# A change to a kernel

A Trainium2 kernel in Tile for eight cores. Each change is traced through the code before it is run; then its result is given, and at the end why.

## The inputs

From the reference program:

~~~python
D_MODEL = 1024
BATCH = 1
SEQ = 256
DEPTH = 2
GRID_W = 64
CTX_LEN = 256
F_GROUPS = 4
F_DIM = 64
F_WIDTH = F_GROUPS * F_DIM
A_HEADS = 4
A_DH = 64
A_DV = 2 * A_DH
A_QK_WIDTH = A_HEADS * 2 * A_DH
A_WIDTH = A_HEADS * A_DV
Q_BLOCK = 128
ROPE_BASE = 10000.0
G_GROUPS = 4
G_DIM = 64
G_WIDTH = G_GROUPS * G_DIM
CHUNK = 128
MIX_WIDTH = F_WIDTH + A_WIDTH + G_WIDTH
IN_COLS = F_WIDTH + 2 * A_QK_WIDTH + A_WIDTH + 2 * G_WIDTH
COL_SPLITS = [F_WIDTH, F_WIDTH + A_QK_WIDTH, F_WIDTH + 2 * A_QK_WIDTH, F_WIDTH + 2 * A_QK_WIDTH + A_WIDTH]
N_EXPERTS = 16
N_EXPERT_GROUPS = 4
EXPERTS_PER_GROUP = N_EXPERTS // N_EXPERT_GROUPS
TOP_K = 2
D_EXPERT = 512
LN_EPS = 1e-5
RMS_EPS = 1e-5
DEEPNORM_ALPHA = (2 * DEPTH) ** 0.25
DEEPNORM_BETA = (8 * DEPTH) ** -0.25
kernel_name = "hybrid_fourier_diffattn_sgu_moe_dit"
_drawn_inputs = setup_float32
def setup_float32(seed: int = 0) -> dict:
    key = jax.random.key(0)
    ks = jax.random.split(key, 22)
    D = D_MODEL
    f32 = jnp.float32
    def nrm(k, shape, scale):
        return jax.random.normal(k, shape, f32) * scale
    return {
        "x": nrm(ks[0], (BATCH, SEQ, D), 1.0),
        "c": nrm(ks[1], (BATCH, D), 1.0),
        "ctx": nrm(ks[2], (BATCH, CTX_LEN, D), 1.0),
        "c_ctx": nrm(ks[3], (D,), 1.0),
        "w_ada": nrm(ks[4], (DEPTH, D, 6 * D), 0.5 * D ** -0.5),
        "b_ada": nrm(ks[5], (DEPTH, 6 * D), 0.02),
        "w_in": nrm(ks[6], (DEPTH, D, IN_COLS), D ** -0.5),
        "w_fourier": nrm(ks[7], (DEPTH, F_GROUPS, F_DIM, F_DIM), F_DIM ** -0.5),
        "diff_lambda": nrm(ks[8], (DEPTH, 4, A_DH), 0.1),
        "diff_subln": 1.0 + nrm(ks[9], (DEPTH, A_DV), 0.02),
        "sgu_ln_g": 1.0 + nrm(ks[10], (DEPTH, G_WIDTH), 0.02),
        "sgu_ln_b": nrm(ks[11], (DEPTH, G_WIDTH), 0.02),
        "sgu_w": nrm(ks[12], (DEPTH, G_GROUPS, CHUNK, CHUNK), CHUNK ** -0.5),
        "sgu_b": 1.0 + nrm(ks[13], (DEPTH, G_GROUPS, CHUNK), 0.02),
        "w_out": nrm(ks[14], (DEPTH, MIX_WIDTH, D), DEEPNORM_BETA * MIX_WIDTH ** -0.5),
        "ln_g": 1.0 + nrm(ks[15], (DEPTH, 2, D), 0.02),
        "ln_b": nrm(ks[16], (DEPTH, 2, D), 0.02),
        "w_router": nrm(ks[17], (D, N_EXPERTS), D ** -0.5),
        "router_bias": nrm(ks[18], (N_EXPERTS,), 0.01),
        "moe_w1": nrm(ks[19], (DEPTH, N_EXPERTS, D, D_EXPERT), D ** -0.5),
        "moe_w3": nrm(ks[20], (DEPTH, N_EXPERTS, D, D_EXPERT), D ** -0.5),
        "moe_w2": nrm(ks[21], (DEPTH, N_EXPERTS, D_EXPERT, D), DEEPNORM_BETA * D_EXPERT ** -0.5),
    }
def setup_float32(seed=0):
    import zlib
    import numpy as np
    out = dict(_drawn_inputs(seed))
    spreads = {}
    factors = {'b_ada': 2.833,
     'diff_lambda': 8.0,
     'diff_subln': 25.701,
     'sgu_ln_g': 44.147,
     'sgu_ln_b': 36.405,
     'sgu_b': 38.259}
    for name, (base, spread) in spreads.items():
        noise = np.random.default_rng([zlib.crc32(name.encode()), seed]).standard_normal(out[name].shape)
        drawn = base * np.exp(spread * noise) if base else spread * noise
        out[name] = jnp.asarray(drawn.astype(out[name].dtype))
    for name, factor in factors.items():
        out[name] = (out[name] * factor).astype(out[name].dtype)
    return out
def setup_inputs():
    return {k: jnp.asarray(v).astype(jnp.bfloat16) for k, v in setup_float32(0).items()}
~~~

## The kernel

This version passes the check below. Parts that the changes do not touch are left out, as marked.

~~~python
import math
import numpy as np
import ml_dtypes
from concourse import mybir
import concourse.bass as bass
F32 = mybir.dt.float32
BF = mybir.dt.bfloat16
A = mybir.AluOpType
AF = mybir.ActivationFunctionType
X = mybir.AxisListType.X
GROUPS = [list(range(8))]
ALPHA = 4.0 ** 0.25
LN_EPS = 1e-5
RMS_EPS = 1e-5
OVERFLOW = True
SHARD = ("core_a", "core_b", "hbm")
def input_shard_spec():
    return {
        "w_ada": (None, None, SHARD),
        "b_ada": (None, SHARD),
        "moe_w1": (None, SHARD, None, None),
        "moe_w3": (None, SHARD, None, None),
        "moe_w2": (None, SHARD, None, None),
    }
def _consts():
    bf = ml_dtypes.bfloat16
    ident = np.eye(128, dtype=np.float32)
    rot = np.zeros((128, 128), np.float32)
    for c in range(2):
        for a in range(2):
            for i in range(16):
# ... lines 32 to 34 left out
                rot[b0, b1] = 1.0
    on1024 = np.full((128, 128), 1.0 / 1024, np.float32)
    on128 = np.full((128, 128), 1.0 / 128, np.float32)
    one = np.ones((128, 128), np.float32)
    k = np.arange(64)
    ang = 2 * np.pi * ((k[:, None] * k[None, :]) % 64) / 64
    cc = np.zeros((128, 128), np.float32)
    cc[:64, :64] = np.cos(ang) / 128
    cc[:64, 64:] = -np.sin(ang) / 128
    pack = np.concatenate([ident, rot, on1024, on128, one, cc], 1).astype(bf)
    t = np.arange(256)
    ang = 2 * np.pi * ((t[:, None] * t[None, :]) % 256) / 256
    d4 = np.stack([np.cos(ang), np.sin(ang)], 0).reshape(2, 2, 128, 2, 128)
    dft = d4.transpose(3, 2, 0, 1, 4).reshape(2, 128, 512).astype(bf)
    inv = 10000.0 ** (-np.arange(0, 32, 2, dtype=np.float64) / 32)
    row = np.repeat(np.arange(4), 64)
    col = np.tile(np.arange(64), 4)
    cs = np.zeros((128, 2, 256), np.float32)
    for c in range(2):
        for a in range(2):
            pos = row if a == 0 else col
            for b in range(2):
                for i in range(16):
                    p = c * 64 + a * 32 + b * 16 + i
                    cs[p, 0] = np.cos(pos * inv[i])
                    cs[p, 1] = np.sin(pos * inv[i])
    tab = np.zeros((2, 128, 768), np.float32)
    for s in range(2):
        tab[s, :, 0:512] = cs.reshape(128, 512)
        tab[s, :, 512:640] = cs[:, 0, s * 128:(s + 1) * 128] / 8
        tab[s, :, 640:768] = cs[:, 1, s * 128:(s + 1) * 128]
    disp = np.zeros((128, 5, 128), np.float32)
    p = np.arange(128)
    for i, T in enumerate((64, 32)):
        same = (p[:, None] // T) == (p[None, :] // T)
        disp[:, 2 * i] = same & (p[:, None] < p[None, :])
        disp[:, 2 * i + 1] = same
    disp[:, 4] = np.arange(128)[None, :]
    return pack, dft, tab, disp.reshape(128, 640).astype(bf)
def kernel(tc, ins, outs):
    nc = tc.nc
    V, S, G, P = nc.vector, nc.scalar, nc.gpsimd, nc.tensor
# ... lines 77 to 85 left out
    es = ExitStack()
    cp = es.enter_context(tc.sbuf_pool(name="const", bufs=1))
    wp = es.enter_context(tc.sbuf_pool(name="wts", bufs=1))
    ap = es.enter_context(tc.sbuf_pool(name="act", bufs=1))
    pp = es.enter_context(tc.psum_pool(name="ps", bufs=4))
    sp = es.enter_context(tc.psum_pool(name="pss", bufs=1))
    tp = es.enter_context(tc.psum_pool(name="pst", bufs=2))
    def dma(out, in_, gate=None, q=None):
        d = (q or nc.sync).dma_start(out=out, in_=in_)
        if gate is not None:
            tc.add_manual_dep(d.ins, gate.ins.name,
                              mybir.DependencyInfo(mybir.DependencyClass.Sync, mybir.DependencyReason.DATA),
                              reason="bulk load behind an exchange")
        return d
    def sdma(out, in_):
        return dma(out, in_, q=nc.scalar)
    def mm(out, lhsT, rhs, start, stop):
        return P.matmul(out, lhsT, rhs, start=start, stop=stop)
    def interleaved(items):
        o, w, r = items[0][:3]
        first = mm(o, w, r, True, False)
        with tc.issue_after(first.ins):
            for i, it in enumerate(items[1:]):
                mm(it[0], it[1], it[2], False, i == len(items) - 2)
    def bank(dt=F32):
        return pp.tile([128, 512], F32, name="bank")
    S.preload_act_table_set("natural_log_exp_and_others")
    epsc = cp.tile([128, 1], F32, name="epsc")
    V.memset(epsc[:], LN_EPS)
    pk = cp.tile([128, 768], BF, name="pk")
    crow = cp.tile([16, 128], BF, name="crow")
    rows = cp.tile([80, 128], BF, name="rows")
    dma(crow[0:8, :], ins["c"][0, :].rearrange("(a p) -> a p", p=128))
    sdma(crow[8:16, :], ins["c_ctx"][:].rearrange("(a p) -> a p", p=128))
    sdma(pk[:], pack_d[:, :])
    ident, rotT, on1024, on128, ones, cc = [pk[:, i * 128:(i + 1) * 128] for i in range(6)]
    def ada_load(l, gate=None):
        t = wp.tile([128, 8, 768], BF, name="wada")
        w = ins["w_ada"][l].rearrange("(a p) f -> p a f", p=128)
        for k in range(2):
            dma(t[:, k * 4:(k + 1) * 4], w[:, k * 4:(k + 1) * 4], gate)
        return t
    wada0 = ada_load(0)
    xr = ap.tile([128, 4, 1024], BF, name="xr", tag="b8", bufs=4)
    dma(xr[:, 0:2, :], ins["x"][0].rearrange("(c p) d -> p c d", p=128))
    dma(xr[:, 2:4, :], ins["ctx"][0].rearrange("(c p) d -> p c d", p=128))
    def win_load(l):
        t = wp.tile([128, 8, 832], BF, name="win")
        w = ins["w_in"][l].rearrange("(a p) f -> p a f", p=128)
        def keys(gate=None):
            dma(t[:, :, 192:320], w[:, :, bass.ds(768 + hh * 128, 128)], gate)
        def rest(gate=None):
            dma(t[:, :, 64:192], w[:, :, bass.ds(256 + hh * 128, 128)], gate)
            dma(t[:, :, 448:704], w[:, :, 2048:2304], gate)
            dma(t[:, :, 704:832], w[:, :, bass.ds(1792 + ss * 128, 128)], gate)
            dma(t[:, :, 320:448], w[:, :, bass.ds(1280 + hh * 128, 128)], gate)
            dma(t[:, :, 0:64], w[:, :, bass.ds(hh * 64, 64)], gate)
        return t, keys, rest
    win0, win0_keys, win0_rest = win_load(0)
    win0_keys()
    tab = cp.tile([128, 768], F32, name="tab")
    sdma(tab[:], tab_d[bass.ds(ss, 1), :, :].rearrange("o p f -> (o p) f"))
    cs = tab[:, 0:512].rearrange("p (k t) -> p k t", k=2)
    csq = tab[:, 512:768].rearrange("p (k t) -> p k t", k=2)
    def gdma(out, in_):
        return dma(out, in_, q=nc.gpsimd)
    def late_dma(out, in_):
        return dma(out, in_, gate_ms[0])
    gdma(rows[0:12, :], ins["b_ada"][:, :].rearrange("l (a p) -> (l a) p", p=128))
    gdma(rows[12:44, :], ins["ln_g"][:, :, :].rearrange("l k (a p) -> (l k a) p", p=128))
    gdma(rows[44:76, :], ins["ln_b"][:, :, :].rearrange("l k (a p) -> (l k a) p", p=128))
    gdma(rows[76:78, :], ins["diff_subln"][:, :])
    def wout_load(l, gate):
        w = ins["w_out"][l]
        ta = wp.tile([128, 4, 1024], BF, name="woa")
        dma(ta[:], w[256:768, :].rearrange("(a p) f -> p a f", p=128), gate)
        ts = wp.tile([128, 2, 1024], BF, name="wos")
        dma(ts[:], w[768:1024, :].rearrange("(a p) f -> p a f", p=128), gate)
        tf = wp.tile([64, 4, 1024], BF, name="wof")
        dma(tf[:], w[0:256, :].rearrange("(a p) f -> p a f", p=64), gate)
        return ta, ts, tf
    def w1_load(l, e, gate):
        t = wp.tile([128, 8, 512], BF, name=f"w1_{e}")
        dma(t[:], ins["moe_w1"][l, e].rearrange("(a p) f -> p a f", p=128), gate)
        return t
    def w3_load(l, e, gate):
        t = wp.tile([128, 8, 512], BF, name=f"w3_{e}")
        dma(t[:], ins["moe_w3"][l, e].rearrange("(a p) f -> p a f", p=128), gate)
        return t
    def w2_load(l, e, gate):
        t = wp.tile([128, 4, 1024], BF, name=f"w2_{e}")
        dma(t[:], ins["moe_w2"][l, e].rearrange("(a p) f -> p a f", p=128), gate)
        return t
    def rsqrt(out, in_, eps):
        S.activation(out, in_, AF.Ln, bias=eps)
        S.activation(out, out, AF.Exp, scale=-0.5)
    tps = tp.tile([128, 512], BF, name="tps")
    P.transpose(tps[:, 0:16], crow[:, :], ident[0:16, 0:16])
    cT = cp.tile([128, 16], F32, name="cT")
    V.tensor_copy(cT[:], tps[:, 0:16])
    cth = cp.tile([128, 16], F32, name="cth")
    S.activation(cth[:], tps[:, 0:16], AF.Exp, scale=-1.0)
    V.tensor_scalar(cth[:], cth[:], 1.0, None, A.add)
    V.reciprocal(cth[:], cth[:])
    cact = cp.tile([128, 2, 8], BF, name="cact")
    V.tensor_tensor(cact[:].rearrange("p a b -> p (a b)"), cth[:], cT[:], A.mult)
    tps = tp.tile([128, 512], BF, name="tps")
    P.transpose(tps[:, 0:78], rows[0:78, :], ident[0:78, 0:78])
    prm = cp.tile([128, 80], F32, name="prm")
    V.tensor_copy(prm[:, 0:78], tps[:, 0:78])
    bada = prm[:, 0:12].rearrange("p (l a) -> p l a", l=2)
    lng = prm[:, 12:44].rearrange("p (l k a) -> p l k a", l=2, k=2)
    lnb = prm[:, 44:76].rearrange("p (l k a) -> p l k a", l=2, k=2)
    subl = cp.tile([128, 2], F32, name="subl")
# ... lines 200 to 203 left out
    def mods(l, wada):
        ps = bank()
        interleaved([(ps[:, i * 2:i * 2 + 2], wada[:, k, i * 128:(i + 1) * 128], cact[:, :, k], k == 7)
                     for kh in range(2) for i in range(6) for k in range(kh * 4, kh * 4 + 4)])
        ms = ap.tile([128, 6, 2], F32, name=f"ms{l}")
        gate_ms[0] = V.tensor_tensor(ms[:], ps[:, 0:12].rearrange("p (i s) -> p i s", s=2),
                        bada[:, l, :].unsqueeze(2).to_broadcast([128, 6, 2]), A.add)
        mr = ap.tile([128, 8, 12], F32, name=f"mr{l}")
        if l == 0:
            late_loads()
        with tc.collective(replica_groups=GROUPS, shared_outs=[mr[:]], sems=1) as c:
            inc = c.remote_dma_broadcast_einops(mr[:], ms[:].rearrange("p i s -> p (i s)"),
                                                remote_sem=c.sems[0], repeat="R p f -> S p R f")
            c.wait_inc(c.sems[0], inc, acquire=[mr[:]])
        return mr[:].rearrange("p r f -> p (r f)").rearrange("p (m a s) -> p m a s", m=6, s=2)
    wsr = cp.tile([128, 2, 2, 128], BF, name="wsr")
    bsb = cp.tile([128, 2, 128], BF, name="bsb")
    gln = cp.tile([128, 2, 2, 128], BF, name="gln")
    wf = cp.tile([64, 2, 64], BF, name="wf")
    dft = cp.tile([128, 2, 2, 128], BF, name="dft")
    dlr = cp.tile([128, 2, 4, 64], BF, name="dlr")
    wrb = cp.tile([128, 8, 16], BF, name="wrb")
    rbb = cp.tile([128, 16], BF, name="rbb")
    disp = cp.tile([128, 5, 128], BF, name="disp")
    def late_loads():
        win0_rest(gate_ms[0])
        for l in range(2):
            late_dma(wsr[:, l], ins["sgu_w"][l, bass.ds(ss * 2, 2), :, :].rearrange("g q p -> q g p"))
        late_dma(gln[:, :, 0, :], ins["sgu_ln_g"][:, bass.ds(ss * 128, 128)].unsqueeze(0).to_broadcast([128, 2, 128]))
        late_dma(gln[:, :, 1, :], ins["sgu_ln_b"][:, bass.ds(ss * 128, 128)].unsqueeze(0).to_broadcast([128, 2, 128]))
        for gg in range(2):
            late_dma(bsb[gg * 64:(gg + 1) * 64, :, :],
                 ins["sgu_b"][:, bass.ds(ss * 2 + gg, 1), :].rearrange("l o q -> o l q").to_broadcast([64, 2, 128]))
        late_dma(wf[:], ins["w_fourier"][:, bass.ds(hh, 1), :, :].rearrange("l o c d -> (o c) l d"))
        late_dma(dft[:].rearrange("p k t n -> p (k t n)"), dft_d[bass.ds(ss, 1), :, :].rearrange("o p f -> (o p) f"))
        late_dma(dlr[:].rearrange("p l k d -> p (l k d)"),
             ins["diff_lambda"][:, :, :].rearrange("l k d -> (l k d)").unsqueeze(0).to_broadcast([128, 512]))
        late_dma(wrb[:], ins["w_router"][:, :].rearrange("(a p) e -> p a e", p=128))
        late_dma(rbb[:], ins["router_bias"][:].unsqueeze(0).to_broadcast([128, 16]))
        late_dma(disp[:].rearrange("p a b -> p (a b)"), disp_d[:, :])
    md0 = mods(0, wada0)
    xT = ap.tile([128, 8, 512], BF, name="xT", tag="b8", bufs=4)
    for dt in range(8):
        tps = tp.tile([128, 512], BF, name="tps")
        for sc in range(4):
            P.transpose(tps[:, sc * 128:(sc + 1) * 128], xr[:, sc, dt * 128:(dt + 1) * 128], ident)
        if dt % 2:
            V.tensor_copy(xT[:, dt, :], tps[:])
        else:
            S.copy(xT[:, dt, :], tps[:])
    xown = ap.tile([128, 8, 64], F32, name="xown")
    G.tensor_copy(
        xown[:].rearrange("p a (s j) -> p a s j", s=4),
        xT[:].rearrange("p a (s t) -> p a s t", s=4)[:, :, :, bass.ds(pid * 16, 16)])
    def derive(l, md):
        s1 = ap.tile([128, 8, 2], F32, name=f"s1_{l}")
        V.tensor_scalar(s1[:], md[:, 1], 1.0, None, A.add)
        s2 = ap.tile([128, 8, 2], F32, name=f"s2_{l}")
        V.tensor_scalar(s2[:], md[:, 4], 1.0, None, A.add)
        a2 = ap.tile([128, 8, 2], F32, name=f"a2_{l}")
        V.tensor_tensor(a2[:], s2[:], lng[:, l, 0, :].unsqueeze(2).to_broadcast([128, 8, 2]), A.mult)
        b2 = ap.tile([128, 8, 2], F32, name=f"b2_{l}")
        V.tensor_tensor(b2[:], s2[:], lnb[:, l, 0, :].unsqueeze(2).to_broadcast([128, 8, 2]), A.mult)
        V.tensor_tensor(b2[:], b2[:], md[:, 3], A.add)
        return s1, a2, b2
    s1_0 = ap.tile([128, 8, 2], F32, name="s1x")
    gate_m = V.tensor_scalar(s1_0[:], md0[:, 1], 1.0, None, A.add)
# ... lines 271 to 273 left out
    hT = ap.tile([128, 8, 512], BF, name="hT", tag="b8", bufs=4)
    for dt in range(8):
        for st in range(2):
            o, i = hT[:, dt, st * 256:(st + 1) * 256], xT[:, dt, st * 256:(st + 1) * 256]
            if st == 1 and dt % 2 == 0:
                S.activation(o, i, AF.Identity, bias=sh0[:, dt, st:st + 1], scale=s1_0[:, dt, st:st + 1])
            else:
                (G if dt in (5, 7) and st == 1 else V).tensor_scalar(
                    o, i, s1_0[:, dt, st:st + 1], sh0[:, dt, st:st + 1], A.mult, A.add)
    _, a2_0, b2_0 = derive(0, md0)
    nlam = cp.tile([128, 2], F32, name="nlam")
    ccw = cp.tile([64, 2, 128], BF, name="ccw")
    wsT = cp.tile([128, 2, 2, 128], BF, name="wsT")
    wrf = cp.tile([128, 8, 16], F32, name="wrf")
    rbf = cp.tile([128, 16], F32, name="rbf")
    def late_prep():
        dl2 = cp.tile([128, 2, 2, 64], F32, name="dl2")
# ... lines 291 to 293 left out
        dls = cp.tile([128, 4], F32, name="dls")
        V.tensor_reduce(dls[:], dl2[:].rearrange("p l a d -> p (l a) d"), X, A.add)
        S.activation(dls[:], dls[:], AF.Exp)
        for l in range(2):
            li = 0.8 - 0.6 * math.exp(-0.3 * l)
# ... lines 299 to 302 left out
    def prep_l(l):
        ps = bank()
        for k in range(2):
            mm(ps[0:64, k * 64:(k + 1) * 64], cc[0:64, k * 64:(k + 1) * 64], wf[:, l, :], True, True)
        S.copy(ccw[:, l, :], ps[0:64, 0:128])
        tps = tp.tile([128, 512], BF, name="tps")
        for gg in range(2):
            P.transpose(tps[:, gg * 128:(gg + 1) * 128], wsr[:, l, gg, :], ident)
        S.copy(wsT[:, l].rearrange("p g q -> p (g q)"), tps[:, 0:256])
    def a2a(dst, src):
        with tc.collective(replica_groups=GROUPS, shared_outs=[dst], sems=1) as c:
            inc = c.remote_dma_broadcast_einops(dst, src, remote_sem=c.sems[0],
                                                rearrange="R p S f -> S p R f")
            c.wait_inc(c.sems[0], inc, acquire=[dst])
    def stage_a(l, win, hv, qsel, gsel, ns):
        fa = 16 * ns
        snd_a = ap.tile([128, 8, fa], BF, name=f"snda{l}", tag="snda")
        snd_s = ap.tile([128, 8, 16 + fa], BF, name=f"snds{l}", tag="snds")
        G.memset(snd_s[64:128, :, 16:16 + fa], 0.0)
        nq = 128 * ns
        kps = bank()
        for dt in range(8):
            kmm = mm(kps[:], win[:, dt, 192:320], hv(dt, 0, 4), dt == 0, dt == 7)
        kT = ap.tile([128, 512], BF, name="kT")
# ... lines 327 to 330 left out
        qT = ap.tile([128, 256], BF, name="qT")
# ... lines 332 to 340 left out
        t1 = ap.tile([128, 384], F32, name="rt1", tag="th", bufs=2)
        t2 = ap.tile([128, 384], F32, name="rt2", tag="th", bufs=2)
# ... lines 343 to 349 left out
        vb = ap.tile([128, 4, 128], BF, name="vb")
# ... lines 351 to 355 left out
        else:
            for dt in range(8):
                mm(vps[:], win[:, dt, 320:448], hv(dt, 0, 4), dt == 0, dt == 7)
            vT = ap.tile([128, 512], BF, name="vT")
            S.copy(vT[:], vps[:])
            tps = tp.tile([128, 512], BF, name="tps")
# ... lines 362 to 370 left out
        with tc.manual_schedule(engines={mybir.EngineType.PE}):
            pieces = []
            for st in range(ns):
                nk = 512 if st == 0 else 256
                k0 = 0 if st == 0 else 256
                eb = ap.tile([128, 2, 512], BF, name=f"e{st}", tag=f"at{st}")
                ls = ap.tile([128, 2], F32, name=f"ls{st}")
                es = []
                for c in range(2):
                    sps = sp.tile([128, 512], F32, name="sps", bufs=2)
                    mm(sps[:, 0:nk], qT[c * 64:(c + 1) * 64, st * 128:(st + 1) * 128],
                       kT[c * 64:(c + 1) * 64, k0:k0 + nk], True, True)
                    nm = ap.tile([128, 1], F32, name=f"nm{st}{c}")
# ... lines 384 to 391 left out
            g2 = ap.tile([128, 384], F32, name="g2", tag="hf")
# ... lines 393 to 397 left out
            fT = ap.tile([64, 512], BF, name="fT")
# ... lines 399 to 401 left out
            for st, (nk, k0, ls, es) in enumerate(pieces):
                V.reciprocal(ls[:], ls[:])
                V.tensor_tensor(ls[:, 1:2], ls[:, 1:2], nlam[:, l:l + 1], A.mult)
                dg = ap.tile([128, 2, 128], BF, name=f"dg{st}", tag="sdg", bufs=2)
# ... lines 406 to 412 left out
                aT = ap.tile([128, 4, 128], BF, name=f"aT{st}", tag=["u", "g3"][st], bufs=2)
                if st == 0:
# ... lines 415 to 419 left out
                    zb = ap.tile([128, 4, 128], BF, name="zb")
# ... lines 421 to 431 left out
            sq = ap.tile([128, 256], BF, name="osq")
# ... lines 433 to 439 left out
            bst = ap.tile([128, 6], F32, name="bst")
            V.bn_stats(bst[:], g2[:, 0:256])
            mv = ap.tile([128, 2], F32, name="mv")
            V.bn_aggr(mv[:], bst[:])
            rsqrt(mv[:, 1:2], mv[:, 1:2], epsc[:, 0:1])
            vn = ap.tile([128, 128], F32, name="vn")
            V.tensor_scalar(vn[:], g2[:, bass.ds(ss * 128, 128)], mv[:, 0:1], mv[:, 1:2], A.subtract, A.mult)
            V.tensor_tensor(vn[:], vn[:], gln[:, l, 0, :], A.mult)
            vnb = ap.tile([128, 128], BF, name="vnb")
            V.tensor_tensor(vnb[:], vn[:], gln[:, l, 1, :], A.add)
            mps = sp.tile([128, 512], F32, name="sps", bufs=2)
            mm(mps[:, 0:nq], on128, sq[:, 0:nq], True, True)
            rst = ap.tile([128, 256], F32, name="orst")
            rsqrt(rst[:, 0:nq], mps[:, 0:nq], epsc[:, 0:1])
            xps = sp.tile([128, 512], F32, name="sps", bufs=2)
# ... lines 455 to 464 left out
            mx = ap.tile([128, 128], F32, name="mx")
# ... lines 466 to 468 left out
        rcv_a = ap.tile([128, 8, fa], BF, name=f"rcva{l}", tag="rcva")
        a2a(rcv_a[:], snd_a[:])
        rcv_s = ap.tile([128, 8, 16 + fa], BF, name=f"rcvs{l}", tag="rcvs")
        a2a(rcv_s[:], snd_s[:])
        return rcv_s, rcv_a
    def bcm(t, T):
        return t.unsqueeze(1).to_broadcast([128, 8, T])
    def bct(t, T):
        return t.unsqueeze(2).to_broadcast([128, 8, T])
    def layernorm(z, T, nm):
        zz = ap.tile([128, 8, 2, T], BF, name="zz", tag="zz")
# ... lines 480 to 486 left out
        sq = ap.tile([128, T], F32, name="lsq", tag="lsq")
# ... lines 488 to 492 left out
        V.tensor_tensor(z[:], z[:], bcm(sq[:], T), A.mult)
    def affine_st(out, xn, a, b, T, ns, eng, tmp):
        n = T // ns
        v = lambda t: t.rearrange("p a (s t) -> p a s t", s=ns)
        c = lambda t: t[:, :, 0:ns].unsqueeze(3).to_broadcast([128, 8, ns, n])
        eng.tensor_tensor(v(tmp[:]), v(xn[:]), c(a), A.mult)
        eng.tensor_tensor(v(out[:]), v(tmp[:]), c(b), A.add)
    res_gate = [None]
    def resid(mmps, g, xo, T, ns, nm):
        n = T // ns
        z = ap.tile([128, 8, T], F32, name="z", tag="qz")
        for hf in range(2):
            hs = slice(hf * 4, hf * 4 + 4)
            zh = z[:, hs].rearrange("p a (s t) -> p a s t", s=ns)
            res_gate[0] = V.tensor_tensor(zh, mmps[:, hs].rearrange("p a (s t) -> p a s t", s=ns),
                                          g[:, hs, 0:ns].unsqueeze(3).to_broadcast([128, 4, ns, n]), A.mult)
            V.scalar_tensor_tensor(z[:, hs].rearrange("p a t -> p (a t)"), xo[:, hs].rearrange("p a t -> p (a t)"),
                                   ALPHA, z[:, hs].rearrange("p a t -> p (a t)"), A.mult, A.add)
        return z
    def stage_b(l, rcv, wout, xo, md, a2, b2, ns, after_mix):
        woa, wos, wof = wout
        T = 32 * ns
# ... lines 515 to 518 left out
        gate_x = G.tensor_copy(ap.tile([128, 1], BF, name="gx")[:], rcv_a[:, 0, 0:1])
        after_mix(gate_x)
        items = []
        for m in range(8):
            mc = slice(m * 128, (m + 1) * 128)
            for h in range(4):
                items.append((o[:, m, :], woa[:, h, mc],
                              rcv_a[:, 2 * h:2 * h + 2, :].rearrange("p c (s j) -> p s c j", j=16)))
        for m in range(8):
            mc = slice(m * 128, (m + 1) * 128)
            for g in range(4):
                items.append((o[:, m, :], wof[:, g, mc],
                              rcv_s[0:64, 2 * g:2 * g + 2, 16:16 + fa].rearrange("p c (s j) -> p s c j", j=16)))
            for q in range(2):
                items.append((o[:, m, :], wos[:, q, mc], rcv_s[:, q:2 * (2 * ns):2, 0:16]))
        interleaved(items)
        z = resid(o, md[:, 2], xo, T, ns, "b")
        layernorm(z, T, "b")
        tmp = ap.tile([128, 8, T], F32, name="tmpv", tag="tmpv")
        hf = ap.tile([128, 8, T], F32, name="hf", tag="hf")
        affine_st(hf, z, a2, b2, T, ns, V, tmp)
        nb = 128 // T
        per = 8 // nb
        W = per * 128
        hb = ap.tile([128, 8, T], BF, name=f"hb{l}", tag="hb")
        S.copy(hb[:, 0:4], hf[:, 0:4])
        S.copy(hb[:, 4:8], hf[:, 4:8])
        lps = bank()
        for dt in range(8):
            for b in range(nb):
                mm(lps[b * T:(b + 1) * T, 0:16], hf[:, dt, :], wrf[:, dt, :], dt == 0, dt == 7)
        tps = tp.tile([128, 512], BF, name="tps")
        for dt in range(8):
            b, k = dt // per, dt % per
            P.transpose(tps[b * T:(b + 1) * T, k * 128:(k + 1) * 128], hb[:, dt, :], ident, tile_position=(0, b * T))
        hts = ap.tile([128, W], BF, name=f"hts{l}", tag="hts")
        S.copy(hts[:], tps[:, 0:W])
        htok = ap.tile([128, 8, W], BF, name=f"htok{l}", tag="b8", bufs=4)
        with tc.collective(replica_groups=GROUPS, shared_outs=[htok[:]], sems=1) as c:
            inc = c.remote_dma_broadcast_einops(htok[:], hts[:], remote_sem=c.sems[0], repeat="R p f -> S p R f")
            c.wait_inc(c.sems[0], inc, acquire=[htok[:]])
        x1 = ap.tile([128, 8, T], F32, name=f"x1_{l}", tag="x1_")
        tg = ap.tile([128, 8, T], F32, name="tmpg", tag="tmpg")
        G.tensor_tensor(tg[:], z[:], bct(lng[:, l, 0, :], T), A.mult)
        G.tensor_tensor(x1[:], tg[:], bct(lnb[:, l, 0, :], T), A.add)
        sc = ap.tile([128, 16], F32, name="sc")
        S.activation(sc[:], lps[:, 0:16], AF.Exp, scale=-1.0)
        V.tensor_scalar(sc[:], sc[:], 1.0, None, A.add)
        V.reciprocal(sc[:], sc[:])
        sel = ap.tile([128, 16], F32, name="sel")
        V.tensor_tensor(sel[:], sc[:], rbf[:], A.add)
        sv = sel[:].rearrange("t (g b) -> t g b", b=2)
        hi = ap.tile([128, 8], F32, name="hi")
        sm = ap.tile([128, 8], F32, name="sm")
# ... lines 573 to 576 left out
        gs = ap.tile([128, 4], F32, name="gs")
        gs2 = ap.tile([128, 4], F32, name="gs2")
# ... lines 579 to 581 left out
        gm = ap.tile([128, 1], F32, name="gm")
# ... lines 583 to 587 left out
        t8 = ap.tile([128, 8], F32, name="t8")
        V.max(t8[:], sel[:])
        mk = ap.tile([128, 16], BF, name="mk")
        V.tensor_scalar(mk[:], sel[:], t8[:, 1:2], None, A.is_ge)
        nmk = ap.tile([128, 16], F32, name="nmk")
        V.tensor_scalar(nmk[:], sel[:], t8[:, 1:2], 10000.0, A.is_lt, A.mult)
        pps = bank()
        ci = 2 * (2 - ns)
        mm(pps[:, 0:16], disp[:, ci, :], mk[:], True, True)
        mm(pps[:, 16:32], disp[:, ci + 1, :], mk[:], True, True)
        gsel = ap.tile([128, 16], F32, name="gsel")
        V.tensor_tensor(gsel[:], mk[:], sc[:], A.mult)
        V.tensor_reduce(gm[:], gsel[:], X, A.add)
        V.reciprocal(gm[:], gm[:])
        gsd = ap.tile([128, 8, 6], F32, name=f"gsd{l}", tag="gsd")
# ... lines 603 to 606 left out
        a2a(grs[l][:, 1:9, :], gsd[:])
        return htok, x1, grs[l]
    def stage_c(l, htok, gr, wts, ns, mid=None):
        T = 32 * ns
        N = 8 * T
        nb = 128 // T
        per = 8 // nb
        iota = disp[:, 4, :]
        V.tensor_tensor(pads[0][:, 8:16, :], gr[:, 1:9, 4:6], gr[:, 0:8, 4:6], A.add)
        V.tensor_tensor(pads[1][:, 8:16, :], pads[0][:, 8:16, :], pads[0][:, 6:14, :], A.add)
        V.tensor_tensor(pads[2][:, 8:16, :], pads[1][:, 8:16, :], pads[1][:, 4:12, :], A.add)
        pos = ap.tile([128, 8, 2], F32, name="pos")
        V.tensor_tensor(pos[:], gr[:, 1:9, 2:4], pads[2][:, 7:15, :], A.add)
        cmx = ap.tile([128, 1], F32, name="cmx")
        cnt = ap.tile([128, 1], mybir.dt.int32, name="cnt")
        ghl = ap.tile([128, 8, 2, 2], BF, name="ghl")
        ysn = ap.tile([128, 2, 8, 4 * T], BF, name=f"ysn{l}", tag="b8", bufs=4)
        def one_pass(k):
            if k:
                pk_ = ap.tile([128, 8, 2], F32, name="posk")
                V.tensor_scalar(pk_[:], pos[:], float(-128 * k), None, A.add)
            else:
                pk_ = pos
            oh = ap.tile([128, 8, 2, 128], BF, name="oh", tag="qz")
            for r in range(8):
                for e in range(2):
                    eng = G if (r % 4 == 3 and e == 1) else V
                    eng.tensor_scalar(oh[:, r, e, :], iota, pk_[:, r, e:e + 1], None, A.is_equal)
            if not k:
                V.tensor_reduce(cmx[:], pads[2][:, 15, :], X, A.max)
                V.tensor_copy(cnt[:], cmx[:])
                V.tensor_copy(ghl[:, :, :, 0], gr[:, 1:9, 0:2])
                V.tensor_tensor(ghl[:, :, :, 1], gr[:, 1:9, 0:2], ghl[:, :, :, 0], A.subtract)
            hs = ap.tile([128, 8, 256], BF, name="hs", tag="at0")
            i = 0
            for kk in range(per):
                pb = [bank() for _ in range(nb)]
                for r in range(8):
                    for b in range(nb):
                        mm(pb[b][:, 0:256], htok[b * T:(b + 1) * T, r, kk * 128:(kk + 1) * 128],
                           oh[b * T:(b + 1) * T, r].rearrange("p e s -> p (e s)"), r == 0, r == 7)
                for b in range(nb):
                    (V.tensor_copy if i % 2 else S.copy)(hs[:, b * per + kk, :], pb[b][:, 0:256])
                    i += 1
            at = ap.tile([128, 2, 4, 128], BF, name="at", tag="at1")
            st_ = ap.tile([128, 2, 512], BF, name="st_", tag="st_")
            gsl = ap.tile([128, 2], F32, name="gsl")
            yt = ap.tile([128, 2, 1024], BF, name="yt", tag="yt")
            for e in range(2):
                w1, w3, w2 = wts[e]
                p1, p3 = bank(), bank()
                for hm in range(2):
                    for w, pt in ((w1, p1), (w3, p3)):
                        for m in range(2 * hm, 2 * hm + 2):
                            mc = slice(m * 128, (m + 1) * 128)
                            for dt in range(8):
                                pmm = mm(pt[:, mc], w[:, dt, mc], hs[:, dt, e * 128:(e + 1) * 128], dt == 0, dt == 7)
                    mh = slice(hm * 256, (hm + 1) * 256)
                    th = ap.tile([128, 256], F32, name="th", tag="th", bufs=2)
                    S.activation(th[:], p1[:, mh], AF.Exp, scale=-1.0)
                    V.tensor_scalar(th[:], th[:], 1.0, 1e30, A.add, A.min)
                    S.activation(th[:], th[:], AF.Ln)
                    S.activation(th[:], th[:], AF.Exp, scale=-1.0)
                    V.tensor_tensor(th[:], th[:], p1[:, mh], A.mult)
                    V.tensor_tensor(at[:, e].rearrange("p m s -> p (m s)")[:, mh], th[:], p3[:, mh], A.mult)
                if not k and e == 0:
                    with tc.issue_after(pmm.ins):
                        gsp = sp.tile([128, 512], F32, name="sps", bufs=2)
                        for ee in range(2):
                            for r in range(8):
                                mm(gsp[:, 2 * ee:2 * ee + 2], oh[0:T, r, ee, :], ghl[0:T, r, ee, :], r == 0, r == 7)
                        V.tensor_reduce(gsl[:], gsp[:, 0:4].rearrange("p (e h) -> p e h", h=2), X, A.add)
                        for ee in range(2):
                            tps = tp.tile([128, 512], BF, name="tps")
                            for r in range(8):
                                P.transpose(tps[:, r * T:(r + 1) * T], oh[0:T, r, ee, :], ident[0:T, 0:T])
                            S.copy(st_[:, ee, 0:N], tps[:, 0:N])
                        if mid is not None:
                            mid()
            if k:
                gsp = sp.tile([128, 512], F32, name="sps", bufs=2)
                for ee in range(2):
                    for r in range(8):
                        mm(gsp[:, 2 * ee:2 * ee + 2], oh[0:T, r, ee, :], ghl[0:T, r, ee, :], r == 0, r == 7)
                V.tensor_reduce(gsl[:], gsp[:, 0:4].rearrange("p (e h) -> p e h", h=2), X, A.add)
                for ee in range(2):
                    tps = tp.tile([128, 512], BF, name="tps")
                    for r in range(8):
                        P.transpose(tps[:, r * T:(r + 1) * T], oh[0:T, r, ee, :], ident[0:T, 0:T])
                    S.copy(st_[:, ee, 0:N], tps[:, 0:N])
            for e in range(2):
                for d2 in range(2):
                    yp = bank()
                    for m in range(4):
                        mm(yp[:], at[:, e, m, :], wts[e][2][:, m, d2 * 512:(d2 + 1) * 512], m == 0, m == 3)
                    dst = yt[:, e, d2 * 512:(d2 + 1) * 512]
                    if d2:
                        V.tensor_scalar(dst, yp[:], gsl[:, e:e + 1], None, A.mult)
                    else:
                        S.activation(dst, yp[:], AF.Copy, scale=gsl[:, e:e + 1])
            for m in range(8):
                yp = bank()
                for e in range(2):
                    mm(yp[:, 0:N], yt[:, e, m * 128:(m + 1) * 128], st_[:, e, 0:N], e == 0, e == 1)
                dst = ysn[:, m // 4].rearrange("p r (a t) -> p r a t", a=4)[:, :, m % 4, :]
                src = yp[:, 0:N].rearrange("p (r t) -> p r t", t=T)
                if k:
                    V.tensor_tensor(dst, src, dst, A.add)
                elif m % 2:
                    V.tensor_copy(dst, src)
                else:
                    S.copy(dst, src)
        one_pass(0)
        if OVERFLOW:
            n = nc.values_load(cnt[0:1, 0:1], min_val=0, max_val=512)
            with tc.If(n > 128):
                for k in range(1, N // 128):
                    one_pass(k)
        yrc = ap.tile([128, 2, 8, 4 * T], BF, name=f"yrc{l}", tag="b8", bufs=4)
        for hf in range(2):
            a2a(yrc[:, hf], ysn[:, hf])
        ps = bank()
        for hf in range(2):
            for r in range(8):
                mm(ps[:, hf * 4 * T:(hf + 1) * 4 * T], ident, yrc[:, hf, r, :], r == 0, r == 7)
        return ps[:, 0:8 * T].rearrange("p (a t) -> p a t", a=8)
    grs = []
    for l in range(2):
        g = ap.tile([128, 9, 6], F32, name=f"gr{l}")
# ... lines 736 to 738 left out
    for i in range(3):
        g = ap.tile([128, 16, 2], F32, name=f"pad{i}")
        G.memset(g[:], 0.0)
        pads.append(g)
    qs = ap.tile([128, 8, 2, 128], BF, name="qs", tag="qz")
# ... lines 744 to 746 left out
    gsx = ap.tile([128, 8, 128], BF, name="gsx", tag="zz")
# ... lines 748 to 752 left out
    def after_mix0(g):
        nxt["w1"], nxt["w3"] = w1_load(0, 1, g), w3_load(0, 1, g)
        nxt["w2"] = w2_load(0, 0, g)
        prep_l(1)
    hall, x1, grc = stage_b(0, rcv, wout0, xown, md0, a2_0, b2_0, 2, after_mix0)
    gg0 = cp.tile([128, 1], F32, name="gg0")
    gate_g = V.tensor_copy(gg0[:], grc[:, 1, 0:1])
    moe0 = [[w1a, w3a, nxt["w2"]], [nxt["w1"], nxt["w3"], w2_load(0, 1, gate_g)]]
    wada1 = ada_load(1, gate_g)
    win1, kk, rr = win_load(1)
    kk(gate_g)
    rr(gate_g)
    wout1 = wout_load(1, gate_g)
    mid = {}
    def mid0():
        md1 = mods(1, wada1)
        s1_1, a2_1, b2_1 = derive(1, md1)
        an = ap.tile([128, 8, 2], F32, name="an")
        bn = ap.tile([128, 8, 2], F32, name="bn")
        V.tensor_tensor(an[:], s1_1[:], lng[:, 0, 1, :].unsqueeze(2).to_broadcast([128, 8, 2]), A.mult)
        V.tensor_tensor(bn[:], s1_1[:], lnb[:, 0, 1, :].unsqueeze(2).to_broadcast([128, 8, 2]), A.mult)
        V.tensor_tensor(bn[:], bn[:], md1[:, 0], A.add)
        mid.update(md1=md1, a2=a2_1, b2=b2_1, an=an, bn=bn)
# ... lines 776 to 780 left out
    hb = ap.tile([128, 8, 64], BF, name="hbn", tag="hb")
    tmp = ap.tile([128, 8, 64], F32, name="tmpv", tag="tmpv")
    affine_st(hb, z, an, bn, 64, 2, V, tmp)
    hag = ap.tile([128, 8, 512], BF, name="hag", tag="b8", bufs=4)
    with tc.collective(replica_groups=GROUPS, shared_outs=[hag[:]], sems=1) as c:
        inc = c.remote_dma_broadcast_einops(hag[:], hb[:].rearrange("p a t -> p (a t)"),
                                            remote_sem=c.sems[0], repeat="R p f -> S p R f")
        c.wait_inc(c.sems[0], inc, acquire=[hag[:]])
    x2 = ap.tile([128, 8, 32], F32, name="x2")
    tg = ap.tile([128, 8, 32], F32, name="tg32", tag="tmpg")
# ... lines 791 to 793 left out
    qs1 = ap.tile([128, 8, 8, 16], BF, name="qs1", tag="qz")
    gs1 = ap.tile([128, 8, 8, 16], BF, name="gs1", tag="zz")
# ... lines 796 to 801 left out
    def hv1(dt, c0, n):
        if n == 1:
            return hag5[:, c0, dt, :, :]
        return hag5[:, c0:c0 + n, dt, :, :]
    rcv = stage_a(1, win1, hv1, lambda dt: qs1[:, dt, :, :].rearrange("p r j -> p (r j)"),
                  lambda dt: gs1[:, dt, :, :].rearrange("p r j -> p (r j)"), 1)
# ... lines 808 to 811 left out
    t32 = ap.tile([128, 8, 32], F32, name="t32", tag="tmpv")
    V.tensor_tensor(t32[:], z[:], bct(lng[:, 1, 1, :], 32), A.mult)
    xo = ap.tile([128, 2, 32, 4], BF, name="xo")
# ... lines 815 to 817 left out
    fo = ap.tile([128, 256], BF, name="fo")
    tps = tp.tile([128, 512], BF, name="tps")
    for d in range(2):
        P.transpose(tps[:, d * 128:(d + 1) * 128], xo[:, d].rearrange("p t q -> p (t q)"), ident)
    V.tensor_copy(fo[:], tps[:, 0:256])
    fin = ap.tile([128, 8, 256], BF, name="fin", tag="b8", bufs=4)
# ... lines 824 to 831 left out
~~~

## The check

Each version is built for the chip and then run in the instruction-level simulator with its race detector on. The run must end, and the outputs must be finite and agree with the reference within bounds. A version can fail by a data race, a semaphore race, a deadlock, NaN or inf, wrong values, a read of memory that it has not written, or a refusal by the build. The simulator fills memory that was never written with NaN and refuses most reads of bytes that still belong to an earlier tile. Tile gives a tile its slot at its first write; tiles of one tag take their slots in the order in which the code first writes them, while other ready work may be reordered; a deadlock over slots is found when the kernel is built.

## Change 1, to the kernel above

~~~diff
--- before.py
+++ after.py
@@ -63,14 +63,14 @@
         tab[s, :, 0:512] = cs.reshape(128, 512)
         tab[s, :, 512:640] = cs[:, 0, s * 128:(s + 1) * 128] / 8
         tab[s, :, 640:768] = cs[:, 1, s * 128:(s + 1) * 128]
-    disp = np.zeros((128, 5, 128), np.float32)
+    disp = np.zeros((128, 6, 128), np.float32)
     p = np.arange(128)
     for i, T in enumerate((64, 32)):
         same = (p[:, None] // T) == (p[None, :] // T)
         disp[:, 2 * i] = same & (p[:, None] < p[None, :])
         disp[:, 2 * i + 1] = same
-    disp[:, 4] = np.arange(128)[None, :]
-    return pack, dft, tab, disp.reshape(128, 640).astype(bf)
+    disp[:, 4:6] = np.arange(256).reshape(1, 2, 128)
+    return pack, dft, tab, disp.reshape(128, 768).astype(bf)
 def kernel(tc, ins, outs):
     nc = tc.nc
     V, S, G, P = nc.vector, nc.scalar, nc.gpsimd, nc.tensor
@@ -224,7 +224,7 @@
     dlr = cp.tile([128, 2, 4, 64], BF, name="dlr")
     wrb = cp.tile([128, 8, 16], BF, name="wrb")
     rbb = cp.tile([128, 16], BF, name="rbb")
-    disp = cp.tile([128, 5, 128], BF, name="disp")
+    disp = cp.tile([128, 6, 128], BF, name="disp")
     def late_loads():
         win0_rest(gate_ms[0])
         for l in range(2):
@@ -611,7 +611,8 @@
         N = 8 * T
         nb = 128 // T
         per = 8 // nb
-        iota = disp[:, 4, :]
+        iota = disp[:, 4:6, :].rearrange("p a b -> p (a b)")
+        cap = 192 if ns == 2 else 128
         V.tensor_tensor(pads[0][:, 8:16, :], gr[:, 1:9, 4:6], gr[:, 0:8, 4:6], A.add)
         V.tensor_tensor(pads[1][:, 8:16, :], pads[0][:, 8:16, :], pads[0][:, 6:14, :], A.add)
         V.tensor_tensor(pads[2][:, 8:16, :], pads[1][:, 8:16, :], pads[1][:, 4:12, :], A.add)
@@ -621,107 +622,112 @@
         cnt = ap.tile([128, 1], mybir.dt.int32, name="cnt")
         ghl = ap.tile([128, 8, 2, 2], BF, name="ghl")
         ysn = ap.tile([128, 2, 8, 4 * T], BF, name=f"ysn{l}", tag="b8", bufs=4)
-        def one_pass(k):
-            if k:
+        def one_pass(base, C):
+            tail = C > 128
+            nch = 3 if tail else 2
+            if base:
                 pk_ = ap.tile([128, 8, 2], F32, name="posk")
-                V.tensor_scalar(pk_[:], pos[:], float(-128 * k), None, A.add)
+                V.tensor_scalar(pk_[:], pos[:], float(-base), None, A.add)
             else:
                 pk_ = pos
-            oh = ap.tile([128, 8, 2, 128], BF, name="oh", tag="qz")
+            oh = ap.tile([128, 8, 2, C], BF, name="oh", tag="oh")
             for r in range(8):
                 for e in range(2):
                     eng = G if (r % 4 == 3 and e == 1) else V
-                    eng.tensor_scalar(oh[:, r, e, :], iota, pk_[:, r, e:e + 1], None, A.is_equal)
-            if not k:
+                    eng.tensor_scalar(oh[:, r, e, :], iota[:, 0:C], pk_[:, r, e:e + 1], None, A.is_equal)
+            if not base:
                 V.tensor_reduce(cmx[:], pads[2][:, 15, :], X, A.max)
                 V.tensor_copy(cnt[:], cmx[:])
                 V.tensor_copy(ghl[:, :, :, 0], gr[:, 1:9, 0:2])
                 V.tensor_tensor(ghl[:, :, :, 1], gr[:, 1:9, 0:2], ghl[:, :, :, 0], A.subtract)
-            hs = ap.tile([128, 8, 256], BF, name="hs", tag="at0")
+            hs = ap.tile([128, 8, 2 * C], BF, name="hs", tag="hs")
             i = 0
             for kk in range(per):
                 pb = [bank() for _ in range(nb)]
                 for r in range(8):
                     for b in range(nb):
-                        mm(pb[b][:, 0:256], htok[b * T:(b + 1) * T, r, kk * 128:(kk + 1) * 128],
+                        mm(pb[b][:, 0:2 * C], htok[b * T:(b + 1) * T, r, kk * 128:(kk + 1) * 128],
                            oh[b * T:(b + 1) * T, r].rearrange("p e s -> p (e s)"), r == 0, r == 7)
                 for b in range(nb):
-                    (V.tensor_copy if i % 2 else S.copy)(hs[:, b * per + kk, :], pb[b][:, 0:256])
+                    (V.tensor_copy if i % 2 else S.copy)(hs[:, b * per + kk, :], pb[b][:, 0:2 * C])
                     i += 1
-            at = ap.tile([128, 2, 4, 128], BF, name="at", tag="at1")
-            st_ = ap.tile([128, 2, 512], BF, name="st_", tag="st_")
-            gsl = ap.tile([128, 2], F32, name="gsl")
-            yt = ap.tile([128, 2, 1024], BF, name="yt", tag="yt")
+            at = ap.tile([128, 2, 4, C], BF, name="at", tag="atk")
+            st_ = ap.tile([128, nch, N], BF, name="st_", tag="st_")
+            gsl = ap.tile([128, nch], F32, name="gsl", tag="gsl")
+            yt = ap.tile([128, nch, 1024], BF, name="yt", tag="yt")
+            chunks = [(0, slice(0, 128), 0, slice(0, 128)), (1, slice(0, 128), 1, slice(0, 128))]
+            if tail:
+                chunks += [(2, slice(0, 64), 0, slice(128, 192)), (2, slice(64, 128), 1, slice(128, 192))]
+            def slots():
+                gsp = sp.tile([128, 512], F32, name="sps", bufs=2)
+                for c, ps_, e, sl in chunks:
+                    for r in range(8):
+                        mm(gsp[ps_, 2 * c:2 * c + 2], oh[0:T, r, e, sl], ghl[0:T, r, e, :], r == 0, r == 7)
+                V.tensor_reduce(gsl[:], gsp[:, 0:2 * nch].rearrange("p (e h) -> p e h", h=2), X, A.add)
+                for c in range(nch):
+                    tps = tp.tile([128, 512], BF, name="tps")
+                    for c2, ps_, e, sl in chunks:
+                        if c2 == c:
+                            for r in range(8):
+                                P.transpose(tps[ps_, r * T:(r + 1) * T], oh[0:T, r, e, sl], ident[0:T, 0:T],
+                                            tile_position=(0, ps_.start))
+                    S.copy(st_[:, c, :], tps[:, 0:N])
             for e in range(2):
                 w1, w3, w2 = wts[e]
-                p1, p3 = bank(), bank()
                 for hm in range(2):
+                    p1, p3 = bank(), bank()
                     for w, pt in ((w1, p1), (w3, p3)):
-                        for m in range(2 * hm, 2 * hm + 2):
-                            mc = slice(m * 128, (m + 1) * 128)
+                        for mi in range(2):
+                            m = 2 * hm + mi
                             for dt in range(8):
-                                pmm = mm(pt[:, mc], w[:, dt, mc], hs[:, dt, e * 128:(e + 1) * 128], dt == 0, dt == 7)
-                    mh = slice(hm * 256, (hm + 1) * 256)
-                    th = ap.tile([128, 256], F32, name="th", tag="th", bufs=2)
-                    S.activation(th[:], p1[:, mh], AF.Exp, scale=-1.0)
+                                pmm = mm(pt[:, mi * C:(mi + 1) * C], w[:, dt, m * 128:(m + 1) * 128],
+                                         hs[:, dt, e * C:(e + 1) * C], dt == 0, dt == 7)
+                    th = ap.tile([128, 2 * C], F32, name="th", tag="th", bufs=2)
+                    S.activation(th[:], p1[:, 0:2 * C], AF.Exp, scale=-1.0)
                     V.tensor_scalar(th[:], th[:], 1.0, 1e30, A.add, A.min)
                     S.activation(th[:], th[:], AF.Ln)
                     S.activation(th[:], th[:], AF.Exp, scale=-1.0)
-                    V.tensor_tensor(th[:], th[:], p1[:, mh], A.mult)
-                    V.tensor_tensor(at[:, e].rearrange("p m s -> p (m s)")[:, mh], th[:], p3[:, mh], A.mult)
-                if not k and e == 0:
+                    V.tensor_tensor(th[:], th[:], p1[:, 0:2 * C], A.mult)
+                    V.tensor_tensor(at[:, e, 2 * hm:2 * hm + 2, :].rearrange("p m s -> p (m s)"), th[:],
+                                    p3[:, 0:2 * C], A.mult)
+                if not base and e == 0:
                     with tc.issue_after(pmm.ins):
-                        gsp = sp.tile([128, 512], F32, name="sps", bufs=2)
-                        for ee in range(2):
-                            for r in range(8):
-                                mm(gsp[:, 2 * ee:2 * ee + 2], oh[0:T, r, ee, :], ghl[0:T, r, ee, :], r == 0, r == 7)
-                        V.tensor_reduce(gsl[:], gsp[:, 0:4].rearrange("p (e h) -> p e h", h=2), X, A.add)
-                        for ee in range(2):
-                            tps = tp.tile([128, 512], BF, name="tps")
-                            for r in range(8):
-                                P.transpose(tps[:, r * T:(r + 1) * T], oh[0:T, r, ee, :], ident[0:T, 0:T])
-                            S.copy(st_[:, ee, 0:N], tps[:, 0:N])
+                        slots()
                         if mid is not None:
                             mid()
-            if k:
-                gsp = sp.tile([128, 512], F32, name="sps", bufs=2)
-                for ee in range(2):
-                    for r in range(8):
-                        mm(gsp[:, 2 * ee:2 * ee + 2], oh[0:T, r, ee, :], ghl[0:T, r, ee, :], r == 0, r == 7)
-                V.tensor_reduce(gsl[:], gsp[:, 0:4].rearrange("p (e h) -> p e h", h=2), X, A.add)
-                for ee in range(2):
-                    tps = tp.tile([128, 512], BF, name="tps")
-                    for r in range(8):
-                        P.transpose(tps[:, r * T:(r + 1) * T], oh[0:T, r, ee, :], ident[0:T, 0:T])
-                    S.copy(st_[:, ee, 0:N], tps[:, 0:N])
-            for e in range(2):
+            if base:
+                slots()
+            for c in range(nch):
                 for d2 in range(2):
                     yp = bank()
-                    for m in range(4):
-                        mm(yp[:], at[:, e, m, :], wts[e][2][:, m, d2 * 512:(d2 + 1) * 512], m == 0, m == 3)
-                    dst = yt[:, e, d2 * 512:(d2 + 1) * 512]
+                    for c2, ps_, e, sl in chunks:
+                        if c2 == c:
+                            for m in range(4):
+                                mm(yp[ps_, :], at[:, e, m, sl], wts[e][2][:, m, d2 * 512:(d2 + 1) * 512],
+                                   m == 0, m == 3)
+                    dst = yt[:, c, d2 * 512:(d2 + 1) * 512]
                     if d2:
-                        V.tensor_scalar(dst, yp[:], gsl[:, e:e + 1], None, A.mult)
+                        V.tensor_scalar(dst, yp[:], gsl[:, c:c + 1], None, A.mult)
                     else:
-                        S.activation(dst, yp[:], AF.Copy, scale=gsl[:, e:e + 1])
+                        S.activation(dst, yp[:], AF.Copy, scale=gsl[:, c:c + 1])
             for m in range(8):
                 yp = bank()
-                for e in range(2):
-                    mm(yp[:, 0:N], yt[:, e, m * 128:(m + 1) * 128], st_[:, e, 0:N], e == 0, e == 1)
+                for c in range(nch):
+                    mm(yp[:, 0:N], yt[:, c, m * 128:(m + 1) * 128], st_[:, c, :], c == 0, c == nch - 1)
                 dst = ysn[:, m // 4].rearrange("p r (a t) -> p r a t", a=4)[:, :, m % 4, :]
                 src = yp[:, 0:N].rearrange("p (r t) -> p r t", t=T)
-                if k:
+                if base:
                     V.tensor_tensor(dst, src, dst, A.add)
                 elif m % 2:
                     V.tensor_copy(dst, src)
                 else:
                     S.copy(dst, src)
-        one_pass(0)
+        one_pass(0, cap)
         if OVERFLOW:
             n = nc.values_load(cnt[0:1, 0:1], min_val=0, max_val=512)
-            with tc.If(n > 128):
-                for k in range(1, N // 128):
-                    one_pass(k)
+            with tc.If(n > cap):
+                for base in range(cap, N, 128):
+                    one_pass(base, 128)
         yrc = ap.tile([128, 2, 8, 4 * T], BF, name=f"yrc{l}", tag="b8", bufs=4)
         for hf in range(2):
             a2a(yrc[:, hf], ysn[:, hf])
~~~

### Trace

1. Hunks in diff order.
 - `_consts`: `disp` goes from 5 to 6 planes. Planes 4 and 5 hold 0..255, and the row is 768 wide.
 - `disp` tile: [128,6,128] BF, 1280 B to 1536 B per partition.
 - `stage_c` head: `iota` is a [128,256] view; `cap` is 192 (ns=2) or 128.
 - `one_pass(base, C)`: `oh` leaves tag "qz" for "oh", `hs` leaves "at0" for "hs", and `at` leaves "at1" for "atk". `st_`, `yt` and `gsl` grow to `nch` chunks.
 - New `chunks` and `slots()`: `gsp` columns 0:6, and transposes at partition 64 of `tps`.
 - Expert loop: `p1, p3` are taken per `hm`, with columns `mi * C`.
 - Down projection, combine, and the `If` over `range(cap, N, 128)`.

2. Constant. Does bf16 hold 0..255 exactly? Eight significant bits do. `np.arange(256).reshape(1, 2, 128)` broadcasts into `disp[:, 4:6]`, and the reshape is 6*128 = 768. Planes 0..3 keep their places for `disp[:, ci, :]`. The declaration of `disp_d` is left out; its width cannot be read. The tile is written by the existing `late_dma(disp[:]...)`, under the same name, before `stage_c`.

3. One-hot and gather, ns=2: T=64, N=512, nb=2, per=4, C=192. `oh[b*64:(b+1)*64, r]` flattens to 384 columns, and `pb[b][:, 0:384]` takes 1536 B, inside a 2 KiB bank. First trip kk=0 fills `hs` rows 0 and 4; a middle trip kk=2 fills 2 and 6; the last kk=3 fills 3 and 7. All eight rows are written. For ns=1, C=128 gives 256 columns and nb=4 banks of the pool's 4. Closed.

4. Expert matmuls. `pt[:, mi*C:(mi+1)*C]` ends at 384 columns, within a bank. Can the `mi`=1 start spoil `mi`=0? The Trainium skill's PSUM page says a first matmul clears bits, not data. The `mi`=0 group has finished at dt=7 and TensorE completes matmuls in order, so its sums stay. `th` is [128,384] F32 = 1536 B, the size of `rt1` in the same tag. `at[:, e, 2*hm:2*hm+2, :]` is contiguous, so its flattening is legal.

5. Bank rotation with `mid()`. For e=0 the four banks go to p1, p3 (hm=0) and p1, p3 (hm=1). `mods` in `mid0` takes the fifth, waiting for the hm=0 `p1`, whose last reader is the multiply into `th`. That reader needs nothing from `mid`. The e=1 pair then takes banks freed by e=0's VectorE reads. `issue_after(pmm.ins)` points to the e=0 last matmul, which is earlier in code. No wait points backwards.

6. `slots()`. `chunks` gives c=0, c=1 over 128 partitions, then c=2 twice: partitions 0:64 for e=0 slots 128:192, and 64:128 for e=1. The `gsp[64:128, 4:6]` matmuls have M=64 from `oh[0:64, r, 1, 128:192]`, K=64. Their start clears quadrants 2 and 3 only, after the earlier groups finished. Every cell of `gsp[:, 0:6]` is written before `V.tensor_reduce`, giving [128,3].
 The transposes write `tps[64:128, r*64:(r+1)*64]` with `tile_position=(0, 64)`, agreeing with the output's start partition. Each run is 64 bf16 elements, even and word aligned. `S.copy(st_[:, c, :], tps[:, 0:N])` reads 512 written columns in all 128 partitions.

7. Down projection and combine. For c=2, `yp[0:64]` takes e=0 and `yp[64:128]` takes e=1, with K=128, M=64. The two groups are in different quadrants, which that page calls independent. `gsl[:, 2:3]` has the matching partition layout, and `st_[:, 2]` too, so `mm(... c == nch - 1)` sums three chunks properly.

8. Overflow. `range(192, 512, 128)` gives 192, 320, 448, covering slots through 575; for ns=1 the list is 128. C=128 makes `tail` false, nch=2. `float(-base)` shifts `pos`. `st_` and `yt` share tags sized to the larger tile. No slot is skipped or counted twice.

9. Space. Is there room? Growth per partition: `oh` +6144 ("qz" stays 4096 for `qs`), `hs` +6144 less 2048 at "at0" (now sized by `e0`), "atk" +3072 ("at1" stays 2048 for `e1`), `st_` +1024, `yt` +2048, `disp` +256. That is 16640 B net, so the total has to be added up, unpadded, from printed tiles only.
 - const: `pk` 1536, `tab` 3072, `disp` 1536, `wsr`, `gln`, `dft`, `dlr`, `wsT`, `dl2` 1024 each, `bsb`, `ccw`, `wrf` 512 each, the rest 1640: 15464.
 - wts: `wada` 12288, `win` 13312, `woa` 8192, `wos` 4096, `wof` 8192, six expert tiles of 8192: 95232.
 - act, "b8" 4 x 8192 = 32768; `ms`, `mr`, `xown`, `derive` tiles, `s1x`: 3360; running 36128.
 - `snda` 512, `snds` 768, `kT` 1024, `qT` 512, "th" 3072, `vb` and `vT` 2048: 44064.
 - "at0", "at1" 4096, `ls`, `nm` 32, "hf" 2048, `fT` 1024, "sdg" 1024, "u" and "g3" 4096, `zb` 1024, `osq` 512, `bst`, `mv` 32, `vn`, `vnb`, `orst`, `mx` 2304: 60256.
 - "rcva", "rcvs" 1280, "zz" 2048, "lsq" 256, "qz" 4096, "tmpv" 2048, "hb" 1024, "hts" 1024, "x1_" 2048, "tmpg" 2048: 76128.
 - router smalls 422, "gsd" 192, `pos` to `posk` 200: 76942.
 - "oh" 6144, "hs" 6144, "atk" 3072, "st_" 3072, "yt" 6144: 101518.
 - `gsl`, `gr`, `pad` 828, `an`, `bn` 128, `x2` 1024, `xo`, `fo` 1024: 104522.
 Sum: 15464 + 95232 + 104522 = 215218 B.

10. Against the limit. The Trainium skill's SBUF page gives 224 KiB active less 16 KiB descriptor scratch, about 208 KiB = 212992 B. The sum exceeds that by 2226 B, and padding and tiles on left-out lines can only add. Before the change the same sum is 198578 B, which fits, so the figure agrees with the passing version. The pools all stay open on `es` while the kernel is written, and each tag owns its slots, so no two tags share these bytes.

11. PSUM: 4 + 2 + 2 banks, unchanged. No further place remains.

12. Weighing. The arithmetic of the 192-slot pass closes everywhere: gather, tail chunk, gate and overflow. The one fault is capacity: three tiles that borrowed space now own tags, and the printed tiles alone pass 208 KiB by 2226 B. It would be met at build, before any instruction runs. The margin is small and the stated limit approximate, which leaves some doubt. The forecast is a refusal for lack of SBUF space.

Verdict before the run: the build refuses it (chance of passing: 32 in 100).

### Result

The version was refused by the build.

~~~text
ValueError: Not enough space for pool "act" with 102.59375 kb per partition, max_allocated=0 in MemoryType.SB. There was 99.625 kb per partition left
Pool allocated at kernel.py:98
~~~

## Trying a fix

Steps 9 and 10 found this: `act` needs 102.59375 KiB (105056 B; step 9 counted 104522) against 99.625 KiB left, short by 3040 B. A repair must free that. `oh` on its old tag "qz" frees 4096 B; `hs` or `at` alone would free 2048 B.

~~~diff
--- before.py
+++ after.py
@@ -631,5 +631,5 @@
             else:
                 pk_ = pos
-            oh = ap.tile([128, 8, 2, C], BF, name="oh", tag="oh")
+            oh = ap.tile([128, 8, 2, C], BF, name="oh", tag="qz")
             for r in range(8):
                 for e in range(2):
~~~

"qz" grows from 4096 to 6144 B and the 6144 B tag "oh" goes, so `act` falls to 100960 B, 1056 B under the limit. The order of owners on "qz" is again that of the passing version: `z` of `stage_b`, `oh`, then the next `z`; `mid0` takes no "qz" tile, so no new slot cycle appears. What remains is a fault hidden behind the refusal, such as the half-bank tail chunk; its traced shapes hold, so passing is likely. Chance of passing: 87 in 100.

The patched version passed the check.

The build accepts the patched version and the check passes, so `act` now fits; it was not run on a chip. The patch cures the fault for the check. It gives up only the own tag of `oh`, which waits for earlier "qz" tiles again. "then the next `z`" rests on left-out lines in layer 0, so that order is likely, not read. By count, `hs` on "at0" and `at` on "at1" together also free 4096 B.

## Why change 1 failed

The rule comes from how pools work: each tag of "act" keeps room for its largest tile times its `bufs`, whether or not the tags are live together. Before the change `oh`, `hs` and `at` lay inside "qz", "at0" and "at1", so of the three only `hs` added space, 2048 B on "at0". Now "qz" and "at1" shrink by nothing, since `qs` and `e1` still fill them. The new tags and the larger tiles, `st_`, `yt` and `disp` among them, add 16640 B, which is 3040 B more than the version before had free.

On a chip. The build refuses this version, so no program exists and nothing reaches a chip.

The trace in hindsight. The forecast was right. Steps 9 and 10 decided it by adding the printed tiles of all three pools. Recounted, the parts 15464 and 95232 B hold, as does the growth of 16640 B with `disp`, where the 4 unpadded bytes of `gsl` are left out.

Step 9 has one false item: `derive` makes four tiles of 64 B per layer, eight in all, so `ms`, `mr`, `xown`, the `derive` tiles and `s1x` take 3488 B, not 3360. The later running totals of "act" are therefore 128 B low: the printed tiles give 104650 B, not 104522, and all three pools 215346 B, not 215218. The same slip carries into the 198578 B and 2226 B of steps 10 and 12; the excess over 212992 B is 2354 B. It does not change the verdict.

The build's total for "act" is 534 B above the trace's: 128 B are the two missed tiles, and 406 B is what padding the small printed tiles to 32 B adds. If the limit is 212992 B, the space already taken by the other pools is 110976 B, 280 B above the trace's 110696. The trace had said that padding and left-out lines could only add. The message gives the room left for "act", not the whole limit, so it does not settle that limit.

Step 2 left the declaration of `disp_d` open because it is not printed. The patched version passed with the six planes of `disp`, and with the tail chunk and both expert loops as the change wrote them. How many tokens an expert received is not shown, so the pass does not show that the overflow passes ran.

To carry over. When a change moves tiles off shared tags onto new ones or enlarges them, sum every tag at its largest tile times its `bufs` over all open SBUF pools. Subtract from an old tag only what its remaining tiles no longer need.
